# Four combined k-steps instead of three in each middle pair, with the operand-sum scratch moved into the staging tile

A Trainium2 kernel in raw Bass, reviewed for correctness before it was run.

## The reference

~~~python
import math
import jax, jax.numpy as jnp
from jax import lax
import numpy as np
D_MODEL = 2048
BATCH = 1
SEQ = 256
DEPTH = 1
H_A = 8
DQK_A = 128
DV_A = 256
D_A = H_A * DV_A
QK_A = H_A * DQK_A
CHUNK = 64
CONV_K = 4
H_B = 16
D_NOPE = 128
D_ROPE = 64
D_HQK = D_NOPE + D_ROPE
D_VB = 128
D_B = H_B * D_VB
Q_LORA = 512
KV_LORA = 512
Q_BLOCK = 128
ROPE_THETA = 10000.0
EPS = 1e-6
NEG_INF = -1e30
SPLIT_SIZES = (QK_A, QK_A, D_A, D_A, H_A, H_A, D_A, Q_LORA, KV_LORA, D_ROPE, D_B, D_MODEL, D_MODEL)
N_IN = sum(SPLIT_SIZES)
def rms_norm(x, g):
    x32 = x.astype(jnp.float32)
    y = x32 * lax.rsqrt(jnp.mean(x32 * x32, axis=-1, keepdims=True) + EPS)
    return (y * g.astype(jnp.float32)).astype(x.dtype)
def causal_depthwise_conv(x, w):
    s_len = x.shape[1]
    xp = jnp.pad(x, ((0, 0), (CONV_K - 1, 0), (0, 0)))
    out = xp[:, CONV_K - 1:] * w[CONV_K - 1]
    for j in range(CONV_K - 1):
        out = out + xp[:, j:j + s_len] * w[j]
    return out
def rope_tables(positions):
    inv_freq = jnp.exp(-math.log(ROPE_THETA) * jnp.arange(0, D_ROPE, 2, dtype=jnp.float32) / D_ROPE)
    ang = positions.astype(jnp.float32)[..., None] * inv_freq
    return jnp.cos(ang)[:, :, None, :], jnp.sin(ang)[:, :, None, :]
def apply_rope(x, cos, sin):
    x32 = x.astype(jnp.float32)
    x1, x2 = jnp.split(x32, 2, axis=-1)
    return jnp.concatenate([x1 * cos - x2 * sin, x2 * cos + x1 * sin], axis=-1).astype(x.dtype)
def mlstm_chunkwise(q, k, v, i_pre, f_pre):
    b_sz, s_len, n_h, dk = q.shape
    dv = v.shape[-1]
    n_chunks = s_len // CHUNK
    f32 = jnp.float32
    def chunks(t):
        t = t.astype(f32).reshape((b_sz, n_chunks, CHUNK, n_h) + t.shape[3:])
        return jnp.moveaxis(t, (1, 3), (0, 2))
    qc_all = chunks(q) * (dk ** -0.5)
    kc_all = chunks(k)
    vc_all = chunks(v)
    ic_all = chunks(i_pre)
    lf_all = jax.nn.log_sigmoid(chunks(f_pre))
    causal = jnp.tril(jnp.ones((CHUNK, CHUNK), dtype=bool))
    def step(carry, xs):
        c_st, n_st, m_st = carry
        qc, kc, vc, ic, fc = xs
        b = jnp.cumsum(fc, axis=-1)
        g = b[..., -1]
        d = jnp.where(causal, b[..., :, None] - b[..., None, :] + ic[..., None, :], NEG_INF)
        inter = b + m_st[..., None]
        m_i = jnp.maximum(jnp.max(d, axis=-1), inter)
        s = jnp.einsum('bhid,bhjd->bhij', qc, kc) * jnp.exp(d - m_i[..., None])
        decay = jnp.exp(inter - m_i)
        num = jnp.einsum('bhij,bhje->bhie', s, vc) + decay[..., None] * jnp.einsum('bhid,bhde->bhie', qc, c_st)
        den = jnp.sum(s, axis=-1) + decay * jnp.einsum('bhid,bhd->bhi', qc, n_st)
        h = num / jnp.maximum(jnp.abs(den), jnp.exp(-m_i))[..., None]
        w = g[..., None] - b + ic
        m_new = jnp.maximum(g + m_st, jnp.max(w, axis=-1))
        carry_scale = jnp.exp(g + m_st - m_new)
        kw = kc * jnp.exp(w - m_new[..., None])[..., None]
        c_new = carry_scale[..., None, None] * c_st + jnp.einsum('bhjd,bhje->bhde', kw, vc)
        n_new = carry_scale[..., None] * n_st + jnp.sum(kw, axis=-2)
        return (c_new, n_new, m_new), h
    init = (jnp.zeros((b_sz, n_h, dk, dv), f32), jnp.zeros((b_sz, n_h, dk), f32), jnp.zeros((b_sz, n_h), f32))
    _, h_all = lax.scan(step, init, (qc_all, kc_all, vc_all, ic_all, lf_all))
    h_all = jnp.moveaxis(h_all, (0, 2), (1, 3)).reshape(b_sz, s_len, n_h, dv)
    return h_all.astype(v.dtype)
def causal_attention(q, k, v):
    b_sz, s_len, n_h, dq = q.shape
    n_blocks = s_len // Q_BLOCK
    scale = dq ** -0.5
    key_idx = jnp.arange(s_len)
    q_blocks = jnp.moveaxis(q.reshape(b_sz, n_blocks, Q_BLOCK, n_h, dq), 1, 0)
    def one_block(args):
        q_blk, blk_id = args
        q_idx = blk_id * Q_BLOCK + jnp.arange(Q_BLOCK)
        s = jnp.einsum('bqhd,bkhd->bhqk', q_blk, k).astype(jnp.float32) * scale
        s = jnp.where(key_idx[None, :] <= q_idx[:, None], s, NEG_INF)
        p = jax.nn.softmax(s, axis=-1).astype(v.dtype)
        return jnp.einsum('bhqk,bkhd->bqhd', p, v)
    o = lax.map(one_block, (q_blocks, jnp.arange(n_blocks)))
    return jnp.moveaxis(o, 0, 1).reshape(b_sz, s_len, n_h, v.shape[-1])
def hybrid_layer(x, cos, sin, norm_g, w_in, gate_bias, conv_w, mlstm_norm_g, w_a,
                 q_lat_g, kv_lat_g, w_uq, w_ukv, q_norm_g, k_norm_g, w_b, w_out):
    b_sz, s_len, _ = x.shape
    h = rms_norm(x, norm_g)
    proj = jnp.einsum('bsd,dn->bsn', h, w_in)
    offsets = [int(o) for o in np.cumsum(SPLIT_SIZES)[:-1]]
    (q_a, k_a, v_a, o_a, i_a, f_a, z_a, c_q, c_kv, k_r, z_b, g_a, g_b) = jnp.split(proj, offsets, axis=-1)
    qk_a = jax.nn.silu(causal_depthwise_conv(jnp.concatenate([q_a, k_a], axis=-1), conv_w))
    q_a, k_a = jnp.split(qk_a, 2, axis=-1)
    h_a = mlstm_chunkwise(q_a.reshape(b_sz, s_len, H_A, DQK_A),
                          k_a.reshape(b_sz, s_len, H_A, DQK_A),
                          v_a.reshape(b_sz, s_len, H_A, DV_A),
                          i_a + gate_bias[:H_A], f_a + gate_bias[H_A:])
    h_a = rms_norm(h_a, mlstm_norm_g.reshape(H_A, DV_A)).reshape(b_sz, s_len, D_A)
    y_a = jnp.einsum('bsc,cd->bsd', jax.nn.sigmoid(o_a) * h_a * jax.nn.silu(z_a), w_a)
    q_b = jnp.einsum('bsr,rn->bsn', rms_norm(c_q, q_lat_g), w_uq).reshape(b_sz, s_len, H_B, D_HQK)
    kv_b = jnp.einsum('bsr,rn->bsn', rms_norm(c_kv, kv_lat_g), w_ukv).reshape(b_sz, s_len, H_B, D_NOPE + D_VB)
    k_nope, v_b = jnp.split(kv_b, [D_NOPE], axis=-1)
    k_b = jnp.concatenate([k_nope, jnp.broadcast_to(k_r[:, :, None, :], (b_sz, s_len, H_B, D_ROPE))], axis=-1)
    q_b = rms_norm(q_b, q_norm_g)
    k_b = rms_norm(k_b, k_norm_g)
    q_b = jnp.concatenate([q_b[..., :D_NOPE], apply_rope(q_b[..., D_NOPE:], cos, sin)], axis=-1)
    k_b = jnp.concatenate([k_b[..., :D_NOPE], apply_rope(k_b[..., D_NOPE:], cos, sin)], axis=-1)
    o_b = causal_attention(q_b, k_b, v_b).reshape(b_sz, s_len, D_B)
    y_b = jnp.einsum('bsc,cd->bsd', o_b * jax.nn.silu(z_b), w_b)
    y = jax.nn.sigmoid(g_a) * y_a + jax.nn.sigmoid(g_b) * y_b
    return x + jnp.einsum('bsd,de->bse', y, w_out)
def first_inputs(seed: int = 0) -> dict:
    key = jax.random.key(seed)
    ks = jax.random.split(key, 16)
    f32 = jnp.float32
    def nrm(k, shape, scale):
        return jax.random.normal(k, shape, f32) * scale
    x = nrm(ks[0], (BATCH, SEQ, D_MODEL), 1.0)
    positions = (jax.random.randint(ks[1], (BATCH, 1), 0, 1024, dtype=jnp.int32)
                 + jnp.arange(SEQ, dtype=jnp.int32)[None, :])
    norm_g = 1.0 + nrm(ks[2], (DEPTH, D_MODEL), 0.02)
    w_in = nrm(ks[3], (DEPTH, D_MODEL, N_IN), D_MODEL ** -0.5)
    kb1, kb2 = jax.random.split(ks[4])
    gate_bias = jnp.concatenate([nrm(kb1, (DEPTH, H_A), 0.1),
                                 jnp.linspace(3.0, 6.0, H_A, dtype=f32)[None, :] + nrm(kb2, (DEPTH, H_A), 0.1)], axis=-1)
    conv_w = nrm(ks[5], (DEPTH, CONV_K, 2 * QK_A), CONV_K ** -0.5)
    mlstm_norm_g = 1.0 + nrm(ks[6], (DEPTH, D_A), 0.02)
    w_a = nrm(ks[7], (DEPTH, D_A, D_MODEL), D_A ** -0.5)
    q_lat_g = 1.0 + nrm(ks[8], (DEPTH, Q_LORA), 0.02)
    kv_lat_g = 1.0 + nrm(ks[9], (DEPTH, KV_LORA), 0.02)
    w_uq = nrm(ks[10], (DEPTH, Q_LORA, H_B * D_HQK), Q_LORA ** -0.5)
    w_ukv = nrm(ks[11], (DEPTH, KV_LORA, H_B * (D_NOPE + D_VB)), KV_LORA ** -0.5)
    q_norm_g = 1.0 + nrm(ks[12], (DEPTH, D_HQK), 0.02)
    k_norm_g = 1.0 + nrm(ks[13], (DEPTH, D_HQK), 0.02)
    w_b = nrm(ks[14], (DEPTH, D_B, D_MODEL), D_B ** -0.5)
    w_out = nrm(ks[15], (DEPTH, D_MODEL, D_MODEL), D_MODEL ** -0.5)
    return {"x": x, "positions": positions, "norm_g": norm_g, "w_in": w_in, "gate_bias": gate_bias,
            "conv_w": conv_w, "mlstm_norm_g": mlstm_norm_g, "w_a": w_a, "q_lat_g": q_lat_g,
            "kv_lat_g": kv_lat_g, "w_uq": w_uq, "w_ukv": w_ukv, "q_norm_g": q_norm_g,
            "k_norm_g": k_norm_g, "w_b": w_b, "w_out": w_out}
def first_block(x, positions, norm_g, w_in, gate_bias, conv_w, mlstm_norm_g, w_a, q_lat_g,
              kv_lat_g, w_uq, w_ukv, q_norm_g, k_norm_g, w_b, w_out):
    cos, sin = rope_tables(positions)
    for l in range(DEPTH):
        x = hybrid_layer(x, cos, sin, norm_g[l], w_in[l], gate_bias[l], conv_w[l], mlstm_norm_g[l],
                         w_a[l], q_lat_g[l], kv_lat_g[l], w_uq[l], w_ukv[l], q_norm_g[l],
                         k_norm_g[l], w_b[l], w_out[l])
    return x
MIX_WIDTH = D_MODEL
FOURIER_WIDTH = MIX_WIDTH // 2
N_FOURIER_GROUPS = 4
FOURIER_GROUP_DIM = FOURIER_WIDTH // N_FOURIER_GROUPS
ATTN_WIDTH = MIX_WIDTH - FOURIER_WIDTH
HEAD_DIM = 128
N_HEADS = ATTN_WIDTH // HEAD_DIM
WINDOW_DILATIONS = ((128, 1), (512, 4), (2048, 16))
D_FF = 4 * D_MODEL
IN_WIDTH = FOURIER_WIDTH + 3 * ATTN_WIDTH
RMS_EPS = 1e-6
def _rmsnorm(x, g):
    xf = x.astype(jnp.float32)
    inv = lax.rsqrt(jnp.mean(xf * xf, axis=-1, keepdims=True) + RMS_EPS)
    return (xf * inv * g.astype(jnp.float32)).astype(x.dtype)
def _alibi_slopes(n_heads):
    return jnp.asarray(2.0 ** (-8.0 * (np.arange(n_heads) + 1) / n_heads), dtype=jnp.float32)
def _dilated_branch(q, k, v, slopes, dilation, radius):
    B, H, S, Dh = q.shape
    M = S // dilation
    blk = radius
    nb = -(-M // blk)
    Mp = nb * blk
    def to_classes(t):
        return t.reshape(B, H, M, dilation, Dh).transpose(0, 1, 3, 2, 4)
    pad0 = ((0, 0), (0, 0), (0, 0))
    qc = jnp.pad(to_classes(q), pad0 + ((0, Mp - M), (0, 0))).reshape(B, H, dilation, nb, blk, Dh)
    kc = jnp.pad(to_classes(k), pad0 + ((blk, Mp - M + blk), (0, 0))).reshape(B, H, dilation, nb + 2, blk, Dh)
    vc = jnp.pad(to_classes(v), pad0 + ((blk, Mp - M + blk), (0, 0))).reshape(B, H, dilation, nb + 2, blk, Dh)
    kw = jnp.concatenate([kc[:, :, :, :-2], kc[:, :, :, 1:-1], kc[:, :, :, 2:]], axis=4)
    vw = jnp.concatenate([vc[:, :, :, :-2], vc[:, :, :, 1:-1], vc[:, :, :, 2:]], axis=4)
    mq = jnp.arange(nb)[:, None, None] * blk + jnp.arange(blk)[None, :, None]
    mk = jnp.arange(nb)[:, None, None] * blk - blk + jnp.arange(3 * blk)[None, None, :]
    rel = mk - mq
    valid = (jnp.abs(rel) <= radius) & (mk >= 0) & (mk < M)
    dist = (dilation * jnp.abs(rel)).astype(jnp.float32)
    s = jnp.einsum('bhrnqd,bhrnkd->bhrnqk', qc, kw).astype(jnp.float32)
    s = s - slopes[None, :, None, None, None, None] * dist
    s = jnp.where(valid, s, -jnp.inf)
    mx = jnp.max(s, axis=-1, keepdims=True)
    p = jnp.exp(s - mx)
    den = jnp.sum(p, axis=-1)
    o = jnp.einsum('bhrnqk,bhrnkd->bhrnqd', p.astype(v.dtype), vw).astype(jnp.float32) / den[..., None]
    def from_classes(t):
        tail = t.shape[5:]
        t = t.reshape((B, H, dilation, Mp) + tail)[:, :, :, :M]
        t = jnp.moveaxis(t, 2, 3)
        return t.reshape((B, H, S) + tail)
    return from_classes(o), from_classes(mx[..., 0]), from_classes(den)
def _dilated_attention(q, k, v):
    slopes = _alibi_slopes(q.shape[1])
    outs, maxes, dens = [], [], []
    for window, dil in WINDOW_DILATIONS:
        o, m, d = _dilated_branch(q, k, v, slopes, dil, (window // 2) // dil)
        outs.append(o); maxes.append(m); dens.append(d)
    mx = jnp.stack(maxes)
    w = jnp.stack(dens) * jnp.exp(mx - jnp.max(mx, axis=0, keepdims=True))
    o = jnp.sum(w[..., None] * jnp.stack(outs), axis=0) / jnp.sum(w, axis=0)[..., None]
    return o
def _fourier_mix(u, w_f):
    B, S, _ = u.shape
    ug = u.reshape(B, S, N_FOURIER_GROUPS, FOURIER_GROUP_DIM).astype(jnp.float32)
    re = jnp.fft.fft2(ug, axes=(1, 3), norm="ortho").real.astype(u.dtype)
    y = jnp.einsum('bsgc,gce->bsge', re, w_f)
    return y.reshape(B, S, FOURIER_WIDTH)
def second_inputs(seed: int = 0) -> dict:
    key = jax.random.key(seed)
    ks = jax.random.split(key, 10)
    f32 = jnp.float32
    x = jax.random.normal(ks[0], (BATCH, SEQ, D_MODEL), f32)
    norm_mix_g = 1.0 + 0.02 * jax.random.normal(ks[1], (DEPTH, D_MODEL), f32)
    w_in = jax.random.normal(ks[2], (DEPTH, D_MODEL, IN_WIDTH), f32) * D_MODEL ** -0.5
    w_fourier = jax.random.normal(ks[3], (DEPTH, N_FOURIER_GROUPS, FOURIER_GROUP_DIM, FOURIER_GROUP_DIM), f32) * FOURIER_GROUP_DIM ** -0.5
    w_out = jax.random.normal(ks[4], (DEPTH, MIX_WIDTH, D_MODEL), f32) * MIX_WIDTH ** -0.5
    norm_mlp_g = 1.0 + 0.02 * jax.random.normal(ks[5], (DEPTH, D_MODEL), f32)
    w_up = jax.random.normal(ks[6], (DEPTH, D_MODEL, D_FF), f32) * D_MODEL ** -0.5
    w_down = jax.random.normal(ks[7], (DEPTH, D_FF, D_MODEL), f32) * D_FF ** -0.5
    norm_final_g = 1.0 + 0.02 * jax.random.normal(ks[8], (D_MODEL,), f32)
    return {"x": x, "norm_mix_g": norm_mix_g, "w_in": w_in, "w_fourier": w_fourier,
            "w_out": w_out, "norm_mlp_g": norm_mlp_g, "w_up": w_up, "w_down": w_down,
            "norm_final_g": norm_final_g}
def second_block(x, norm_mix_g, w_in, w_fourier, w_out, norm_mlp_g, w_up, w_down, norm_final_g):
    B, S, _ = x.shape
    h = x
    for layer in range(DEPTH):
        u = _rmsnorm(h, norm_mix_g[layer])
        proj = jnp.einsum('bsd,de->bse', u, w_in[layer])
        u_f = proj[..., :FOURIER_WIDTH]
        qkv = proj[..., FOURIER_WIDTH:].reshape(B, S, 3, N_HEADS, HEAD_DIM)
        q = jnp.transpose(qkv[:, :, 0], (0, 2, 1, 3)) * (HEAD_DIM ** -0.5)
        k = jnp.transpose(qkv[:, :, 1], (0, 2, 1, 3))
        v = jnp.transpose(qkv[:, :, 2], (0, 2, 1, 3))
        y_f = _fourier_mix(u_f, w_fourier[layer])
        y_a = _dilated_attention(q, k, v).astype(h.dtype)
        y_a = jnp.transpose(y_a, (0, 2, 1, 3)).reshape(B, S, ATTN_WIDTH)
        y = jnp.concatenate([y_f, y_a], axis=-1)
        h = h + jnp.einsum('bse,ed->bsd', y, w_out[layer])
        u = _rmsnorm(h, norm_mlp_g[layer])
        a = jnp.einsum('bsd,df->bsf', u, w_up[layer])
        a = jnp.square(jax.nn.relu(a))
        h = h + jnp.einsum('bsf,fd->bsd', a, w_down[layer])
    return _rmsnorm(h, norm_final_g)
def setup_inputs(seed=0):
    out = dict(first_inputs(seed))
    for name, value in second_inputs(seed + 1).items():
        if name != "x":
            out[name + "_2"] = value
    return out
def reference(
    x, positions, norm_g, w_in, gate_bias, conv_w, mlstm_norm_g, w_a, q_lat_g, kv_lat_g, w_uq,
    w_ukv, q_norm_g, k_norm_g, w_b, w_out, norm_mix_g_2, w_in_2, w_fourier_2, w_out_2,
    norm_mlp_g_2, w_up_2, w_down_2, norm_final_g_2,
):
    x = first_block(
        x, positions, norm_g, w_in, gate_bias, conv_w, mlstm_norm_g, w_a, q_lat_g, kv_lat_g,
        w_uq, w_ukv, q_norm_g, k_norm_g, w_b, w_out,
    )
    return second_block(
        x, norm_mix_g_2, w_in_2, w_fourier_2, w_out_2, norm_mlp_g_2, w_up_2, w_down_2,
        norm_final_g_2,
    )
_drawn_inputs = setup_inputs
def setup_inputs(seed=0):
    import zlib
    import numpy as np
    out = dict(_drawn_inputs(seed))
    spreads = {}
    factors = {'norm_g': 6.729,
     'mlstm_norm_g': 31.607,
     'q_lat_g': 8.0,
     'kv_lat_g': 8.0,
     'q_norm_g': 8.0,
     'k_norm_g': 8.0,
     'norm_mix_g_2': 19.491,
     'norm_mlp_g_2': 19.856,
     'norm_final_g_2': 7.493}
    for name, (base, spread) in spreads.items():
        noise = np.random.default_rng([zlib.crc32(name.encode()), seed]).standard_normal(out[name].shape)
        drawn = base * np.exp(spread * noise) if base else spread * noise
        out[name] = __import__('jax').numpy.asarray(drawn.astype(out[name].dtype))
    for name, factor in factors.items():
        out[name] = (out[name] * factor).astype(out[name].dtype)
    return out
~~~

## The kernel before

This version passed the check below.

Parts that the change does not touch are left out, as marked.

~~~python
import concourse.bass as bass
from concourse import mybir
from contextlib import ExitStack, contextmanager
import numpy as np
P = 128
TOK, TT = 256, 2
D = 2048
KT = D // P
CW = 512
H_A, DK_A, DV_A = 8, 128, 256
H_B, D_NOPE, D_ROPE, D_HQK = 16, 128, 64, 192
H_2, HD_2 = 8, 128
LORA = 512
FG, FD = 4, 256
N_COS = FD // 2 + 1
N_SLABS = 4
EPS = 1e-6
BIG = 1e30
PIECE = 2 * CW
RING = 4
NORM_FULL = 8
NORM_LORA = 2
NORM_UP = 4
UP_W = 256
UP_CHUNKS = D // UP_W
UNITS = 1 + 4 * (4 + 4 + 8 + 4 + 2 + 8) + 14 + 4 * (4 + 4 + 4) + 4 * 8 + 4 * 4 + 4 * N_SLABS * 8
STEPS = 8
SUM_AT = (1, 2, 4, 5)
PAIRS = 2 * N_SLABS - 1
END_ORDER = (2, 3, 0, 1)
UNITS_MLP = UNITS - N_SLABS * 32
SUM_AT_MID = (1, 3, 5)
UNITS_MID = (155, 171, 219)
PAIRS_MID = len(UNITS_MID)
MID_ORDER = (2, 0, 3, 1)
UNITS_IN = 1 + 4 * 6
PAIRS_IN = 7
GROUPS_IN = (1, 4)
SUM_AT_IN = [(2, 5)] + [(3, 5)] * 4 + [(2, 5)] * 2
ORDER_IN = [(0, 2, 1, 3, 5, 4, 6, 7) if at[0] == 2 else (0, 2, 3, 1, 5, 4, 6, 7) for at in SUM_AT_IN]
def _sum_units():
    units = [UNITS_IN + STEPS * p + i for p in range(PAIRS_IN) for i in SUM_AT_IN[p]]
    units += [f + i for f in UNITS_MID for i in SUM_AT_MID]
    first = [UNITS_MLP + 32 * (q // 2) + 16 + STEPS * (q % 2) for q in range(PAIRS)]
    return units + [f + i for f in first for i in SUM_AT]
SUM_UNITS = _sum_units()
SUMS_IN = 2 * PAIRS_IN
SUMS_MID = PAIRS_MID * len(SUM_AT_MID)
PAIRS_PRE = PAIRS_IN + PAIRS_MID
MS_PRE = len(GROUPS_IN) + SUMS_MID
def _pieces():
    where, first = [], []
    for u in range(UNITS):
        first.append(len(where))
        if u in SUM_UNITS:
            where += [(u, 0, PIECE, False), (u, PIECE, CW, False), (u, 0, PIECE, True), (u, PIECE, PIECE, True)]
        else:
            where += [(u, 0, PIECE, False), (u, PIECE, PIECE, False)]
    return where, first
WHERE, FIRST_PIECE = _pieces()
PIECES = len(WHERE)
DEEP = FIRST_PIECE[UNITS_MLP]
RING_DEEP = RING + 2
def place_of(piece):
    if piece < DEEP:
        return piece % RING
    if piece >= PIECES - RING:
        return piece % RING + RING_DEEP
    n = (piece - DEEP) % RING_DEEP
    return RING + n if n < 2 else (DEEP + n - 2) % RING
CONSTS = {}
PARAMS = {}
def _columns(table, names):
    at = 0
    for name, n in names:
        table[name] = slice(at, at + n)
        at += n
    return at
N_CONSTS = _columns(CONSTS, [("ident", 128), ("attn_mask", 384), ("ml_mask", 256)])
EARLY = {}
N_EARLY = _columns(EARLY, [("tri", 128), ("ones", 128), ("inv_freq", 32)])
N_PARAMS = _columns(PARAMS, [("norm_g", 16), ("ml_g", 16), ("q_lat_g", 4), ("kv_lat_g", 4), ("q_nope_g", 1),
                             ("k_nope_g", 1), ("mix_g", 16), ("mlp_g", 16), ("conv_w", 64), ("gate_b", 16),
                             ("q_rope_g", 64), ("k_rope_g", 64)])
LATENT = ("r0", "v0", "r1", "v1", "k0", "v2", "k1", "v3", "k2", "q0", "k3", "q1", "q2", "q3")
def _latent_groups():
    put = {(c, j): [] for c in range(15) for j in range(8)}
    for c, name in enumerate(LATENT):
        kind, m = name[0], int(name[1])
        later = {"r": (4, 5), "k": (3, 4, 5), "q": (0, 1), "v": ()}[kind]
        for part, n in enumerate(later):
            put[c + 1 + n // 2, n % 2].append((kind, m, part))
    for g, at in enumerate(((8, 0), (9, 0), (13, 0), (13, 1), (14, 0), (14, 1), (14, 3), (14, 4))):
        put[at].append(("a", 0, g))
    return put
LATENT_GROUPS = _latent_groups()
ASIDE = (2, 3, 4)
class Tally:
    def __init__(self):
        self.n, self.reg, self.step = 0, None, 0
    def add(self, k=1):
        self.n += k
    def at(self, ahead=0):
        v = self.n + ahead
        return v if self.reg is None else self.reg * self.step + v
    def cycle(self, period):
        v = self.n // period + 1
        return v if self.reg is None else self.reg * (self.step // period) + v
@contextmanager
def loop(eng, count, steps):
    with eng.Fori(0, count) as i:
        first = {t: t.n for t in steps}
        for t, k in steps.items():
            t.reg, t.step = i, k
        yield i
    for t, k in steps.items():
        assert t.n == first[t] + k, (t.n - first[t], k)
        t.n, t.reg = first[t] + count * k, None
def build(nc, stream, x_in, consts_in, early_in, params_in, pos_in, dft_in, alibi_in, fg_in, wf_in, z_store, ga_store, gb_store,
          out):
    f32, f32r, i32 = mybir.dt.float32, mybir.dt.float32r, mybir.dt.int32
    ALU, ACT, AX = mybir.AluOpType, mybir.ActivationFunctionType, mybir.AxisListType
    MUL, ADD, SUB, MAX, MIN = ALU.mult, ALU.add, ALU.subtract, ALU.max, ALU.min
    ctx = ExitStack()
    with ctx:
        base = 16512
        K = 1024
        def place(name, shape, dt, kb):
            return nc.alloc_sbuf_tensor_at(name, shape, dt, offset=base + int(kb * K))
        raw = place("raw", [P, RING, 2 * PIECE], f32, 0)
        w_hi = place("w_hi", [P, RING, PIECE], f32r, 32)
        w_lo = place("w_lo", [P, RING, PIECE], f32r, 48)
        a_both = place("a_both", [P, KT, 2, TOK], f32r, 64)
        a_hi, a_lo = a_both[:, :, 0, :], a_both[:, :, 1, :]
        nat = place("nat", [P, TT, D], f32, 96)
        qk_t = place("qk_t", [P, 2 * H_A, TOK], f32, 112)
        v_a = place("v_a", [P, TT, H_A, DV_A + 1], f32, 128)
        lat_hi = place("lat_hi", [P, 8, TOK], f32r, 144.25)
        lat_lo = place("lat_lo", [P, 8, TOK], f32r, 152.25)
        z1 = place("z1", [P, TT, D], f32, 160.25)
        z2 = place("z2", [P, TT, D], f32, 176.25)
        scr = place("scr", [P, D], f32, 160.25)
        small = place("small", [P, TOK], f32, 170.25)
        qn_t = place("qn_t", [P, H_B, TOK], f32, 112)
        kn_t = place("kn_t", [P, H_B, TOK], f32, 128)
        yb = place("yb", [P, TT, D], f32, 144.25)
        qr_t = place("qr_t", [P, H_B // 2, TOK], f32, 160.25)
        kr_t = place("kr_t", [P, H_B // 2, TOK], f32, 168.25)
        v_b = place("v_b", [P, TT, D], f32, 176.25)
        xs_hi = place("xs_hi", [P, 2, 4, P], f32r, 144.25)
        xs_lo = place("xs_lo", [P, 2, 4, P], f32r, 148.25)
        joined = place("joined", [P, 4, CW], f32, 152.25)
        w_sum_vo = place("w_sum_vo", [P, 2, 2 * PIECE], f32, 160.25)
        w_sum_z = place("w_sum_z", [P, 2, 2 * PIECE], f32, 176.25)
        x_whole = place("x_whole", [P, CW], f32, 188.25)
        xs = place("xs", [P, 4, P], f32, 190.25)
        ga = place("ga", [P, TT, D], f32, 112)
        gb = place("gb", [P, TT, D], f32, 128)
        x_of = {"r0": place("x_r0", [P, TT, CW], f32, 64), "r1": place("x_r1", [P, TT, CW], f32, 72),
                "k0": place("x_k0", [P, TT, CW], f32, 80), "k2": place("x_k2", [P, TT, CW], f32, 76),
                "q0": place("x_q0", [P, TT, CW], f32, 72), "q1": place("x_q1", [P, TT, CW], f32, 76),
                "q2": place("x_q2", [P, TT, CW], f32, 92), "q3": place("x_q3", [P, TT, CW], f32, 88)}
        roped_of = [place("roped0", [P, TT, CW], f32, 68), place("roped1", [P, TT, CW], f32, 76)]
        shared_of = [place(f"shared{m}", [P, TT, 4 * D_ROPE], f32, kb) for m, kb in enumerate((84, 86, 84, 86))]
        rope_b = place("rope_b", [P, TT, CW], f32, 84)
        sq_odd = place("sq_odd", [P, TT, CW], f32, 88)
        sq_last = place("sq_last", [P, TT, CW], f32, 92)
        cos_g = place("cos_g", [P, TT, D_ROPE], f32, 94)
        sin_g = place("sin_g", [P, TT, D_ROPE], f32, 94.5)
        dft = place("dft", [P, 2, 3 * FD], f32, 112)
        wf = place("wf", [P, FG, 2, FD], f32, 118)
        g_sb = place("g_sb", [P, 2, 2, FD], f32, 126)
        cos_part = place("cos_part", [P, 2, N_COS], f32, 130)
        re_sb = place("re_sb", [P, 2, FD], f32, 134)
        y2 = place("y2", [P, TT, H_2 * HD_2], f32, 136)
        q2_t = place("q2_t", [P, H_2, TOK], f32, 144.25)
        k2_t = place("k2_t", [P, H_2, TOK], f32, 152.25)
        v2 = place("v2", [P, TT, H_2 * HD_2], f32, 160.25)
        uf = place("uf", [P, TT, FG * FD], f32, 168.25)
        alibi = place("alibi", [P, H_2, 2 * TOK], f32, 176.25)
        m_hi = place("m_hi", [P, KT, TOK], f32r, 112)
        m_lo = place("m_lo", [P, KT, TOK], f32r, 128)
        w_sum_mid = place("w_sum_mid", [P, 2, 2 * PIECE], f32, 160.25)
        mid_whole = place("mid_whole", [P, CW], f32, 168.25)
        mid_s = place("mid_s", [P, 4, P], f32, 170.25)
        mid_hi = [place(f"mid_hi{i}", [P, 4, P], f32r, 176.25 + 4 * i) for i in range(len(SUM_AT_MID))]
        mid_lo = [place(f"mid_lo{i}", [P, 4, P], f32r, 178.25 + 4 * i) for i in range(len(SUM_AT_MID))]
        w_hi_end = place("w_hi_end", [P, RING, PIECE], f32r, 64)
        w_lo_end = place("w_lo_end", [P, RING, PIECE], f32r, 80)
        w_hi_deep = place("w_hi_deep", [P, 2, PIECE], f32r, 144.25)
        w_lo_deep = place("w_lo_deep", [P, 2, PIECE], f32r, 152.25)
        ms_at = [160.25 + 4 * i for i in range(3)] + [190.25]
        ms_hi = [place(f"ms_hi{i}", [P, 4, P], f32r, ms_at[i]) for i in range(len(SUM_AT))]
        ms_lo = [place(f"ms_lo{i}", [P, 4, P], f32r, ms_at[i] + 2) for i in range(len(SUM_AT))]
        ms = place("ms", [P, 4, P], f32, 172.25)
        w_sum = place("w_sum", [P, 2, 2 * PIECE], f32, 174.25)
        fg = place("fg", [P, D], f32, 174.25)
        hi_places = [w_hi[:, i, :] for i in range(RING)] + [w_hi_deep[:, i, :] for i in range(2)]
        hi_places += [w_hi_end[:, i, :] for i in range(RING)]
        lo_places = [w_lo[:, i, :] for i in range(RING)] + [w_lo_deep[:, i, :] for i in range(2)]
        lo_places += [w_lo_end[:, i, :] for i in range(RING)]
        e_at = 180.25
        early = place("early", [P, N_EARLY], f32, e_at)
        mrow = place("mrow", [8, 2, P + TOK], f32, e_at + 2)
        sm = place("sm", [P, TT, 80], f32, e_at + 5)
        tmp = place("tmp", [P, TT, 32], f32, e_at + 6)
        f_nat = place("f_nat", [P, TT, 8], f32, e_at + 7)
        lf = place("lf", [P, TT, 8], f32, e_at + 7.25)
        at = 192.25
        cst = place("cst", [P, N_CONSTS], f32, at)
        at += N_CONSTS * 4 / K
        par = place("par", [P, N_PARAMS], f32, at)
        at += N_PARAMS * 4 / K
        at = -(-at * K // 32) * 32 / K
        stg = place("stg", [P, TT, CW], f32, at)
        stg2 = place("stg2", [P, TT, CW], f32, at + 4)
        at += 8
        drain = {2: stg2[:, 1, :], 3: stg[:, 0, :], 0: stg2[:, 0, :], 1: stg[:, 1, :]}
        joined_mid = {0: stg2[:, 0, :], 2: stg2[:, 1, :], 1: stg[:, 0, :], 3: stg[:, 1, :]}
        x_of["k1"] = x_of["k3"] = stg
        squares_of = {"r0": stg2, "r1": sq_odd, "k0": stg2, "k1": sq_odd, "k2": stg2, "q0": sq_odd, "k3": stg2,
                      "q1": sq_odd, "q2": stg2, "q3": sq_last}
        def little(name, shape, dt=f32):
            nonlocal at
            n = 1
            for s in shape[1:]:
                n *= s
            t = place(name, shape, dt, at)
            at += -(-n * 4 // 32) * 32 / K
            return t
        neg_half = little("neg_half", [P, 32])
        pick = little("pick", [P, 8], f32r)
        e_warm = pick[:, 0:1]
        kr = little("kr", [P, TT, 64])
        cos = little("cos", [P, TT, 32])
        sin = little("sin", [P, TT, 32])
        k_even = place("k_even", [P, TOK], f32, at)
        m_parts = little("m_parts", [P, TOK], f32r)
        a_nat = little("a_nat", [P, TT, 8])
        expm = little("expm", [P, TT, 8])
        pos_i = little("pos_i", [P, TT], i32)
        pos_f = little("pos_f", [P, TT])
        ss1 = little("ss1", [P, TT])
        ms1 = little("ms1", [P, TT])
        inv1 = little("inv1", [P, TT])
        ss_l = little("ss_l", [P, 2, TT])
        ms_l = little("ms_l", [P, 2, TT])
        inv_l = little("inv_l", [P, 2, TT])
        ml_ss = little("ml_ss", [P, TT])
        ml_r = little("ml_r", [P, TT])
        ml_t = little("ml_t", [P, TT])
        ml_ms = little("ml_ms", [P, TT])
        ml_f = little("ml_f", [P, TT])
        ss_kr = little("ss_kr", [P, TT])
        ss_q = little("ss_q", [P, TT, H_B])
        ss_qr = little("ss_qr", [P, TT, H_B])
        inv_q = little("inv_q", [P, TT, H_B])
        ss_k = little("ss_k", [P, TT, 4])
        inv_k = little("inv_k", [P, TT, 4])
        nmax = little("nmax", [P, 2, TT])
        nb = little("nb", [P, 2, TT])
        den = little("den", [P, 2, TT])
        rden = little("rden", [P, TT])
        ss2 = little("ss2", [P, TT, 4])
        inv2 = little("inv2", [P, TT])
        inv3 = little("inv3", [P, TT])
        inv3_sq = little("inv3_sq", [P, TT])
        inv3_neg = little("inv3_neg", [P, TT])
        inv4 = little("inv4", [P, TT])
        k_rot = (k_even[:, :], cst[:, CONSTS["ml_mask"]])
        assert base + at * K <= nc.sbuf_usable_end, (at, nc.sbuf_usable_end)
        def psum(name, shape=(P, 512)):
            return ctx.enter_context(nc.psum_tensor(name, list(shape), f32))
        proj_all = psum("proj", (P, 4, 512))
        proj = [proj_all[:, i, :] for i in range(4)]
        tbank = [psum(f"tbank{i}") for i in range(2)]
        bank_a = psum("bank_a")
        bank_b = psum("bank_b")
        parts = (tbank + [bank_a, bank_b], proj)
        parts_in = ([bank_a, bank_b] + tbank, proj)
        x_banks = tbank + [proj[2], proj[3], bank_a, bank_b] + tbank
        ident = cst[:, CONSTS["ident"]]
        def w_sums(i):
            if i < 2 * 5:
                return w_sum_vo[:, i % 2, :]
            if i < SUMS_IN:
                return w_sum_z[:, i % 2, :]
            if i < SUMS_IN + SUMS_MID:
                return w_sum_mid[:, (i - SUMS_IN) % len(SUM_AT_MID) % 2, :]
            return w_sum[:, i % 2, :]
        def par_c(name, i=0):
            s = PARAMS[name]
            return par[:, s.start + i:s.start + i + 1]
        def sem(name):
            return ctx.enter_context(nc.semaphore(name))
        first_half = sem("first_half")
        raw_landed = [sem(f"raw_landed{i}") for i in range(RING)]
        w_rounded = sem("w_rounded")
        w_rest = sem("w_rest")
        w_used = sem("w_used")
# ... lines 301 to 393 left out
        GATED_IN = 2 + 8 + 8
# ... lines 395 to 495 left out
        def _(pe):
# ... lines 497 to 622 left out
            def stg_slot(j, n, by=by_dve, at=(1, 2)):
                if j == 1:
                    pe.wait_ge(staged, n)
                if j in at:
                    group(from_nat(stg, at.index(j)), by)
            for i in range(1, 4):
                project(a_hi, a_lo, slot=lambda j: stg_slot(j, i, at=(1, 3)))
# ... lines 630 to 767 left out
            def probs_b(h):
                pe.wait_ge(p_ready, h + 1)
                group(lambda b: stg[:, h % 2, b * P:(b + 1) * P], by_act, n=3)
                return by_act.n
            def values_b(h, n):
# ... lines 773 to 810 left out
            def pair_mid(m):
# ... lines 812 to 814 left out
                for step in range(STEPS):
                    if step == SUM_AT_MID[0]:
                        pe.wait_ge(proj_read, chunk.at() * 2)
                    if step in SUM_AT_MID:
                        i = SUM_AT_MID.index(step)
                        sum_step(2 * step, whole, mixed, a_hi, a_lo, mid_hi[i], mid_lo[i],
                                 len(GROUPS_IN) + len(SUM_AT_MID) * m + i + 1, i == 0, i == len(SUM_AT_MID) - 1)
                    elif step == STEPS - 1:
                        end_step(2 * step, whole, a_hi, a_lo, MID_ORDER)
# ... lines 824 to 849 left out
            def probs_2(h):
                pe.wait_ge(p_ready, H_B + h + 1)
                group(lambda b: stg[:, h % 2, b * P:(b + 1) * P], by_act)
                return by_act.n
            def values_2(h, n):
# ... lines 855 to 1025 left out
        def _(act):
            piece, done, chunk, tr, seq = Tally(), Tally(), Tally(), Tally(), Tally()
            sums = Tally()
            A = nc.scalar.activation
# ... lines 1030 to 1114 left out
            def stage(inv, n):
                for t, b in enumerate(banks()):
                    last = A(stg[:, t, :], b[:, :], ACT.Copy, scale=inv[:, t:t + 1])
                    last.then_inc(proj_read, 1)
                act.wait_ge(proj_read, chunk.at() * 2)
# ... lines 1120 to 1143 left out
            def take_o(p, n):
                act.wait_ge(whole_added, 4 * (p + 1))
                for t in range(TT):
                    if n == 0:
                        act.wait_ge(gated, tiles.at(2))
                        A(stg[:, t, :], joined[:, 2 * t, :], ACT.Sigmoid, scale=inv1[:, t:t + 1]).then_inc(proj_read, 1)
                    else:
                        A(stg2[:, t, :], joined[:, 2 * t + 1, :], ACT.Sigmoid, scale=inv1[:, t:t + 1]).then_inc(sig, 1)
                if n:
                    tiles.add(2)
            def take_z(p, n):
                act.wait_ge(whole_added, 4 * (p + 1))
                for t in range(TT):
                    act.wait_ge(gated, tiles.at(2))
                    A((stg, stg2)[n][:, t, :], joined[:, 2 * t + n, :], ACT.Sigmoid, scale=inv1[:, t:t + 1]).then_inc(sig, 1)
                tiles.add(2)
            def take(p, n):
# ... lines 1161 to 1187 left out
            for i in range(2):
# ... lines 1189 to 1197 left out
                for t in range(TT):
                    square_sum(stg2[:, t, :], stg[:, t, :], ss_l[:, i, t:t + 1])
            for h in range(H_A):
                def slot(j, h=h):
# ... lines 1202 to 1206 left out
                    if j == 4:
                        act.wait_ge(ml_o, h + 1)
                        for t, b in enumerate((bank_b, bank_a)):
                            A(stg[:, t, 0:DV_A], b[:, 0:DV_A], ACT.Square, accum_out=ml_ss[:, t:t + 1]).then_inc(ml_q, 1)
                pieces(slot=slot)
                dst = z2 if h < 4 else z1
# ... lines 1213 to 1259 left out
            def heads_b(n):
# ... lines 1261 to 1266 left out
                if odd and h + 1 < H_B:
                    h += 1
                    act.wait_ge(b_ready, h + 1)
                    s = stg[:, h % 2, :]
                    A(s[:, 0:P], s[:, 0:P], ACT.Exp, bias=nb[:, h % 2, 0:1], scale=inv_q[:, 0, h:h + 1],
                      accum_out=den[:, h % 2, 0:1])
# ... lines 1273 to 1319 left out
            def round_mid(m, j):
                i = j - 3
                if 0 <= i < len(SUM_AT_MID):
                    act.wait_ge(ms_summed, len(GROUPS_IN) + len(SUM_AT_MID) * m + i + 1)
                    A(mid_hi[i][:, :, :], mid_s[:, :, :], ACT.Copy).then_inc(ms_rounded, 1)
            def pair_mid(m, inner):
                for step in range(STEPS):
                    def slot(j):
                        inner(step, j)
                        if step == SUM_AT_MID[-1] + 1 and j == 0:
                            act.wait_ge(w_used, done.at(RING))
                            if m == 0:
                                act.wait_ge(gated, GATED_IN + 2)
                            act.wait_ge(sumsq, sums.at())
                            A(joined_mid[0], proj[0][:, :], ACT.Copy).then_inc(m_copied, 1)
                    pieces(4 if step in SUM_AT_MID else 2, slot=slot)
                chunk.add(2)
            act.wait_ge(g_in[0], 16)
# ... lines 1338 to 1348 left out
            def pair_gates(step, j):
                plain = [s for s in range(STEPS) if s not in SUM_AT_MID]
                if step in plain[:2] and j < 2:
                    gates(1 + plain.index(step), j)
# ... lines 1353 to 1398 left out
            def heads_2(n):
# ... lines 1400 to 1404 left out
                if odd and h + 1 < H_2:
                    h += 1
                    act.wait_ge(b_ready, H_B + h + 1)
                    s = stg[:, h % 2, :]
                    for t in range(TT):
                        last = A(s[:, t * TOK:(t + 1) * TOK], s[:, t * TOK:(t + 1) * TOK], ACT.Exp,
# ... lines 1411 to 1482 left out
            def pair(q):
                for step in range(STEPS):
                    def slot(j):
                        if q % 2 == 0 and step == 0 and j == 0:
                            round_hidden(UP_CHUNKS - 1)
                        if step == SUM_AT[-1] and j == 2:
# ... lines 1489 to 1495 left out
                            A(drain[0], m, ACT.Copy, scale=inv3_sq[:, 0:1]).then_inc(mixed_scaled, 1)
                            A(stg[:, 0, :], m, ACT.Copy).then_inc(m_copied, 1)
                    if step == STEPS - 1:
                        drain_whole(q)
# ... lines 1500 to 1503 left out
            for n in range(N_SLABS):
                for c in range(UP_CHUNKS):
# ... lines 1506 to 1520 left out
                    b = proj_all[:, 2 * (chunk.n % 2):2 * (chunk.n % 2) + 2, TOK:2 * TOK]
                    A(stg[:, c % 2, :].rearrange("p (f t) -> p f t", f=2), b, ACT.Copy).then_inc(crossed, 1)
                    chunk.add()
                pair(2 * n)
# ... lines 1525 to 1546 left out
        def _(dve):
            piece, done, chunk, tr, seq, his = (Tally() for _ in range(6))
            V = nc.vector
# ... lines 1550 to 1750 left out
            def take_o(n):
# ... lines 1752 to 1754 left out
                for t in range(TT):
                    tiles.add()
                    dve.wait_ge(sig, tiles.at())
                    chain(V.tensor_tensor(stg2[:, t, :], stg2[:, t, :], stg[:, t, :], MUL))
                    V.scalar_tensor_tensor(nat[:, t, i * CW:(i + 1) * CW], joined[:, 2 * t + 1, :], inv1[:, t:t + 1],
                                           stg2[:, t, :], MUL, MUL).then_inc(gated, 1)
                    dve.wait_ge(gated, tiles.at(2))
                    dve.sem_inc(proj_read, 1)
            def take_z(n):
                i = (tiles.n - 8) // 2
                for t in range(TT):
                    tiles.add()
                    dve.wait_ge(sig, tiles.at())
                    V.scalar_tensor_tensor(z1[:, t, i * CW:(i + 1) * CW], joined[:, 2 * t + n, :], inv1[:, t:t + 1],
                                           (stg, stg2)[n][:, t, :], MUL, MUL).then_inc(gated, 1)
                    dve.wait_ge(gated, tiles.at(2))
                    dve.sem_inc(proj_read, 1)
# ... lines 1772 to 1940 left out
                for kind, m, part in LATENT_GROUPS[c, j]:
                    if kind == "a":
                        low(a_hi, a_lo, 2 * part, "ml_g", 2 * part, [bank_b] if part in ASIDE else tbank)
                        aside.add(part in ASIDE)
                    else:
                        tr.add()
            def finish_head(h, n, dst, gate):
                dve.wait_ge(o_done, n + 1)
                chain(V.reciprocal(rden[:, :], den[:, h % 2, :]))
                for t in range(TT):
                    o, b = dst[:, t, h * P:(h + 1) * P], bank_b[:, t * P:(t + 1) * P]
                    if gate:
                        last = V.scalar_tensor_tensor(o, b, rden[:, t:t + 1], o, MUL, MUL)
                    else:
                        last = V.tensor_scalar(o, b, rden[:, t:t + 1], None, MUL)
                last.then_inc(o_read, 1)
            def turn_tail(j, g=None):
                if 1 <= j <= 6:
                    low(a_hi, a_lo, 2 * (j - 1), g, 2 * (j - 1))
            def turn_head(j, g=None):
                if 2 <= j <= 3:
                    low(a_hi, a_lo, 2 * (j + 4), g, 2 * (j + 4))
            def heads_b(n):
                h, odd = divmod(n, 2)
                if not odd:
                    if h >= 0:
                        tr.add()
                    h += 1
                    if h == H_B:
                        return
                    s = stg[:, h % 2, 0:384]
                    dve.wait_ge(s_done, h + 1)
                    if h > 1:
                        dve.wait_ge(o_done, h - 1)
                    V.tensor_tensor(s, bank_a[:, 0:384], cst[:, CONSTS["attn_mask"]], ADD).then_inc(s_read, 1)
                    dve.wait_ge(s_read, h + 1)
                    V.tensor_reduce(nmax[:, h % 2, 0:1], s[:, 0:P], AX.X, MAX, negate=True).then_inc(dve_seq, 1)
                    seq.add()
                    chain(V.tensor_reduce(nmax[:, h % 2, 1:2], s[:, P:384], AX.X, MAX, negate=True))
                    if h % 4 == 0:
                        dve.wait_ge(pow_done, (14, 16, 17, 18)[h // 4])
                    V.tensor_tensor(nb[:, h % 2, :], nmax[:, h % 2, :], inv_q[:, :, h], MUL).then_inc(b_ready, 1)
                elif h >= 0:
                    if h % 4 == 0:
                        dve.wait_ge(yb_in[h // 4], 16)
                    finish_head(h, h, yb, True)
            for c in range(len(LATENT)):
                def slot(j, c=c):
                    latent_slot(c, j)
                    if c == 13:
                        heads_b(j - 2)
                pieces(NORM_LORA, slot=slot)
                if LATENT[c][0] == "v":
                    m = int(LATENT[c][1])
                    if m == 0:
                        dve.wait_ge(z_out, 16 * 6)
                    dve.wait_ge(proj_read, chunk.n * 2)
                    V.tensor_scalar(v_b[:, 0, m * CW:(m + 1) * CW], banks()[0][:, :], inv_l[:, 1, 0:1], None,
                                    MUL).then_inc(proj_read, 1)
                else:
                    chunk.add()
            for c in range(4):
                def slot(j, c=c):
                    if c == 0:
                        latent_slot(14, j)
                    heads_b(8 * c + j)
                    if c == 3:
                        turn_tail(j)
                pieces(slot=slot)
                chunk.add()
            def sums_mid(m, j):
                i, n = j - 3, len(SUM_AT_MID)
                at = len(GROUPS_IN) + n * m
                if 1 <= i <= n:
                    dve.wait_ge(ms_rounded, at + i)
                    V.tensor_tensor(mid_lo[i - 1][:, :, :], mid_s[:, :, :], mid_hi[i - 1][:, :, :].bitcast(f32),
                                    SUB).then_inc(ms_rest, 1)
                if 0 <= i < n:
                    g = SUM_AT_MID[i]
                    dve.wait_ge(ms_rest, at + i)
                    chain(V.tensor_tensor(mid_whole[:, :].rearrange("p (a b) -> p a b", a=2),
                                          a_hi[:, 2 * g:2 * g + 2, :].bitcast(f32),
                                          a_lo[:, 2 * g:2 * g + 2, :].bitcast(f32), ADD))
                    x = mid_whole[:, :].rearrange("p (b c) -> p b c", b=4)
                    V.tensor_tensor(mid_s[:, 0, :], x[:, 0, :], x[:, 1, :], ADD)
                    chain(V.tensor_tensor(mid_s[:, 1, :], x[:, 1, :], x[:, 3, :], SUB))
                    chain(V.tensor_tensor(mid_s[:, 2, :], x[:, 3, :], mid_s[:, 0, :], SUB))
                    V.tensor_tensor(mid_s[:, 3, :], x[:, 2, :], mid_s[:, 2, :], ADD).then_inc(ms_summed, 1)
            def join_mid(m, part):
                mixed, s = proj, joined_mid
                if part == 0:
                    dve.wait_ge(m_copied, PAIRS_IN + m + 1)
                    chain(V.tensor_tensor(s[2], mixed[2][:, :], s[0], ADD))
                    V.tensor_tensor(s[1], mixed[1][:, :], s[2], ADD).then_inc(dve_seq, 1)
                    seq.add()
                else:
                    chain(V.tensor_tensor(s[2], mixed[3][:, :], s[2], ADD))
                    V.tensor_tensor(s[3], mixed[1][:, :], s[2], ADD).then_inc(part_read, 1)
                    dve.wait_ge(part_read, 5 * (PAIRS_IN + m) + 1)
                    dve.sem_inc(proj_read, 4)
            def whole_ready(m, i):
                if i < 3:
                    dve.wait_ge(part_done, 3 * (PAIRS_IN + m) + i + 1)
                else:
                    dve.wait_ge(w_used, done.at(RING + 2))
            def pair_mid(m, inner, end):
                for step in range(STEPS):
                    def slot(j):
                        inner(step, j)
                        if step == SUM_AT_MID[-1] + 1:
                            join_mid(m, j)
                            if j == 1:
                                inner(STEPS, 0)
                    if step == STEPS - 1:
                        end()
                    pieces(4 if step in SUM_AT_MID else 2, slot=slot)
                chunk.add(2)
            def gate_a(c):
                for t in range(TT):
                    y = nat[:, t, c * CW:(c + 1) * CW]
                    dve.wait_ge(sig, 8 + 8 + 4 * c + 2 * t + 2)
                    V.tensor_tensor(y, y, ga[:, t, c * CW:(c + 1) * CW], MUL).then_inc(dve_seq, 1)
                    seq.add()
            def gate_b(c):
                for t, b in enumerate(banks()):
                    cols = slice(c * CW, (c + 1) * CW)
                    y = nat[:, t, cols]
                    V.tensor_tensor(stg2[:, t, :], b[:, :], gb[:, t, cols], MUL).then_inc(proj_read, 1)
                    dve.wait_ge(proj_read, chunk.at(-1) * 2 + t + 1)
                    dve.wait_ge(dve_seq, seq.at())
                    V.tensor_tensor(y, y, stg2[:, t, :], ADD).then_inc(gated, 1)
            def end_gates():
                whole = parts_in[0]
                dve.wait_ge(dve_seq, seq.at())
                for i, o in enumerate(MID_ORDER):
                    t, n = divmod(o, 2)
                    cols = slice((1 + n) * CW, (2 + n) * CW)
                    s, y = joined_mid[o], nat[:, t, cols]
                    whole_ready(0, i)
                    V.tensor_tensor(s, whole[o][:, :], s, SUB if o in (1, 2) else ADD).then_inc(part_read, 1)
                    dve.wait_ge(part_read, 5 * PAIRS_IN + 2 + i)
                    chain(V.tensor_tensor(s, s, gb[:, t, cols], MUL))
                    V.tensor_tensor(y, y, s, ADD).then_inc(gated, 1)
            def first_gates(j):
                turn_head(j)
                sums_mid(0, j)
            def pair_gates(step, j):
                plain = [s for s in range(STEPS) if s not in SUM_AT_MID]
                if step == plain[1] and j == 1:
                    gate_a(1)
                if step == STEPS:
                    gate_a(2)
            def last_gates(j):
                turn_tail(j)
                if j == 7:
                    gate_a(3)
            pieces(slot=first_gates)
            gate_a(0)
            gate_b(0)
            pair_mid(0, pair_gates, end_gates)
            pieces(slot=last_gates)
            gate_b(3)
            def add_chunk(c, other):
                for t, b in enumerate(banks()):
# ... lines 2105 to 2152 left out
            def heads_2(n):
                h, odd = divmod(n, 2)
                if not odd:
# ... lines 2156 to 2160 left out
                    n = H_B + h
                    s = stg[:, h % 2, :]
                    if h == 0:
                        dve.wait_ge(alibi_in_s, 16)
# ... lines 2165 to 2229 left out
            def add_mixed(q, part):
                mixed, n1 = parts[1 - q % 2], 2 * (q % 2)
                out = lambda t, n: nat[:, t, (n1 + n) * CW:(n1 + n + 1) * CW]
                u, w = stg[:, 0, :], stg[:, 1, :]
                if part == 0:
                    dve.wait_ge(w_used, done.at(RING + 4))
# ... lines 2236 to 2278 left out
            for n in range(N_SLABS):
                for c in range(UP_CHUNKS):
# ... lines 2281 to 2300 left out
                    V.tensor_tensor(s.rearrange("p (f t) -> p f t", f=2), b,
                                    stg[:, c % 2, :].rearrange("p (f t) -> p f t", f=2), ADD).then_inc(proj_read, 2)
                    chunk.add()
                    dve.wait_ge(proj_read, chunk.at() * 2)
# ... lines 2305 to 2345 left out
def _around_pair(w):
    return [_units(w[:, :CW]), _pair_units(w[:, CW:3 * CW], SUM_AT_MID), _units(w[:, 3 * CW:])]
def _stream(i):
    s = np.cumsum([0, 1024, 1024, 2048, 2048, 8, 8, 2048, 512, 512, 64, 2048, 2048, 2048])
# ... lines 2350 to 2418 left out
def kernel(**inputs):
# ... lines 2420 to 2437 left out
    ap = {n: nc.dram_tensor(n, a.shape, mybir.dt.from_np(a.dtype), kind="ExternalInput").ap() for n, a in arrays.items()}
    stores = [nc.dram_tensor(n, (P, TT, D), f32, kind="Internal").ap() for n in ("z_store", "ga_store", "gb_store")]
    out = nc.dram_tensor("out", (TOK, D), f32, kind="ExternalOutput").ap()
# ... lines 2441 to 2444 left out
~~~

## The change

Each of the three middle projection pairs (units 155, 171 and 219) forms block sums for some of its eight k-steps, so that those steps need fewer products. The change raises these steps from 1, 3, 5 to 1, 2, 4, 5, the pattern the MLP pairs already use. A fourth pair of `mid_hi`/`mid_lo` tiles is placed, and the scratch `mid_whole`/`mid_s` moves from the space of `w_sum_mid` into the two halves of `stg`. Piece, sum and semaphore counts follow from `SUM_AT_MID`.

~~~diff
--- before.py
+++ after.py
@@ -28,9 +28,9 @@
 SUM_AT = (1, 2, 4, 5)
 PAIRS = 2 * N_SLABS - 1
 END_ORDER = (2, 3, 0, 1)
 UNITS_MLP = UNITS - N_SLABS * 32
-SUM_AT_MID = (1, 3, 5)
+SUM_AT_MID = (1, 2, 4, 5)
 UNITS_MID = (155, 171, 219)
 PAIRS_MID = len(UNITS_MID)
 MID_ORDER = (2, 0, 3, 1)
 UNITS_IN = 1 + 4 * 6
@@ -180,10 +180,8 @@
         alibi = place("alibi", [P, H_2, 2 * TOK], f32, 176.25)
         m_hi = place("m_hi", [P, KT, TOK], f32r, 112)
         m_lo = place("m_lo", [P, KT, TOK], f32r, 128)
         w_sum_mid = place("w_sum_mid", [P, 2, 2 * PIECE], f32, 160.25)
-        mid_whole = place("mid_whole", [P, CW], f32, 168.25)
-        mid_s = place("mid_s", [P, 4, P], f32, 170.25)
         mid_hi = [place(f"mid_hi{i}", [P, 4, P], f32r, 176.25 + 4 * i) for i in range(len(SUM_AT_MID))]
         mid_lo = [place(f"mid_lo{i}", [P, 4, P], f32r, 178.25 + 4 * i) for i in range(len(SUM_AT_MID))]
         w_hi_end = place("w_hi_end", [P, RING, PIECE], f32r, 64)
         w_lo_end = place("w_lo_end", [P, RING, PIECE], f32r, 80)
@@ -216,8 +214,9 @@
         stg2 = place("stg2", [P, TT, CW], f32, at + 4)
         at += 8
         drain = {2: stg2[:, 1, :], 3: stg[:, 0, :], 0: stg2[:, 0, :], 1: stg[:, 1, :]}
         joined_mid = {0: stg2[:, 0, :], 2: stg2[:, 1, :], 1: stg[:, 0, :], 3: stg[:, 1, :]}
+        mid_whole, mid_s = stg[:, 0, :], stg[:, 1, :].rearrange("p (b c) -> p b c", b=4)
         x_of["k1"] = x_of["k3"] = stg
         squares_of = {"r0": stg2, "r1": sq_odd, "k0": stg2, "k1": sq_odd, "k2": stg2, "q0": sq_odd, "k3": stg2,
                       "q1": sq_odd, "q2": stg2, "q3": sq_last}
         def little(name, shape, dt=f32):
@@ -2017,12 +2016,12 @@
                                     SUB).then_inc(ms_rest, 1)
                 if 0 <= i < n:
                     g = SUM_AT_MID[i]
                     dve.wait_ge(ms_rest, at + i)
-                    chain(V.tensor_tensor(mid_whole[:, :].rearrange("p (a b) -> p a b", a=2),
+                    chain(V.tensor_tensor(mid_whole.rearrange("p (a b) -> p a b", a=2),
                                           a_hi[:, 2 * g:2 * g + 2, :].bitcast(f32),
                                           a_lo[:, 2 * g:2 * g + 2, :].bitcast(f32), ADD))
-                    x = mid_whole[:, :].rearrange("p (b c) -> p b c", b=4)
+                    x = mid_whole.rearrange("p (b c) -> p b c", b=4)
                     V.tensor_tensor(mid_s[:, 0, :], x[:, 0, :], x[:, 1, :], ADD)
                     chain(V.tensor_tensor(mid_s[:, 1, :], x[:, 1, :], x[:, 3, :], SUB))
                     chain(V.tensor_tensor(mid_s[:, 2, :], x[:, 3, :], mid_s[:, 0, :], SUB))
                     V.tensor_tensor(mid_s[:, 3, :], x[:, 2, :], mid_s[:, 2, :], ADD).then_inc(ms_summed, 1)
~~~

## The check

The check is the build for the chip, then a run in the instruction-level simulator with its race detector on. The run must end, and the outputs must be finite and agree with the reference within bounds. The ways it can end:

A. it passes
B. a data race: two accesses to the same memory (SBUF, PSUM or DRAM) that nothing orders, a PSUM bank conflict among them
C. a semaphore race: a wait that different increments can meet, or an increment or clear that is not ordered with a wait and can change what the wait sees
D. deadlock or hang: instructions wait on each other for ever, whether the build finds the cycle, the simulator stops, or the run times out
E. NaN or inf turns up in an output or on the way
F. wrong values: finite, but they differ from the reference by more than the check allows
G. a read of memory that was never written or still holds another tile's data, or an access out of bounds
H. the build refuses the kernel: no space, an operand or instruction that the hardware rules do not allow, or a check of the builder such as low-precision accumulation
I. the chip stops the program with an error

## The review, before the run

**Why the scratch moves.** `w_sum_mid` covers 160.25–176.25 KiB, so its second slot is 168.25–176.25. The old scratch at 168.25 and 170.25 lay inside that slot. The second sum now belongs to unit 157 instead of 158, and unit 157 can land once unit 153 (j = 4, 5 of the preceding chunk) leaves the raw ring. The scratch is now live through j = 7, so the old address would have collided. `stg` removes the overlap.

**`stg` as scratch, first pair.** The last attention reader is PE's `probs_b(15)`. DVE runs `finish_head(15)` at `heads_b(31)` (c = 3, j = 7) and waits `o_done` for 16. ACT's exponentials precede that through `p_ready`. DVE first writes `mid_whole` at j = 3 of the next chunk, so this is ordered.

**`stg` as scratch, second and third pairs.** `end_gates` uses `stg` through `joined_mid[1]` and `[3]` on DVE. `gate_b(3)` then waits on `dve_seq` before the next sums. `heads_2` should close through the same `finish_head`, and its output must be transposed before tiles 12–15. No shown ACT use of `stg` falls in these chunks.

**Scratch handshake.** At j = 3..6 DVE makes sum i = j−3 and ACT's `round_mid` waits `ms_summed`. At j = 4..7 DVE waits `ms_rounded` for `at + i`, writes `mid_lo[i-1]`, then waits `ms_rest` before overwriting. Eight slots hold all four sums, the last `mid_lo` at j = 7. Totals are 2 + 4m + i + 1 on all engines, and `MS_PRE` becomes 14. `join_mid` reuses `stg` at step 6, after DVE saw the last `ms_rounded`.

**Operands.** Groups 1, 2, 4, 5 read tiles 2–5 and 8–11. For the first two pairs `turn_tail` finishes tiles 0–11 in the chunk before, so there none is early.

**New tiles.** `mid_hi[3]` is 188.25–190.25 and `mid_lo[3]` 190.25–192.25, ending where `cst` begins. They alias the tails of `v_b` and `alibi`; those readers finish before `ms_summed`. The `alibi` load already had to wait for the last sum step, still step 5. `w_used` waits at step 6 cover reuse in the next pair.

**Gates.** `plain` becomes [0, 3, 6, 7]. ACT runs `gates(1)` at step 0 and `gates(2)` at step 3. DVE's `gate_a(1)` at step 3 needs `sig` up to 24, already issued, and `gate_a(2)` still follows the step 6 join. No cycle appears.

**Ring.** Each pair gains two pieces, so `DEEP` and `PIECES` shift by 6. `place_of` and `FIRST_PIECE` are computed, and the ring continues for any remainder modulo 4. Stream layout uses the same `SUM_AT_MID`.

**Shapes.** Both scratch names are now access patterns. Slicing and `rearrange` on such patterns already occur elsewhere, for example `stg[:, c % 2, :].rearrange(...)`.

**Numerics.** One more combined step adds a little cancellation. The MLP pairs already use four of eight, though attention logits after the second pair are sharp.

**Least trusted place.** Reuse of the `w_sum_mid` slots is the weak point. Before, slot 0 went from step 1 to step 5, four units apart. Now the slots go 1→4 and 2→5, three units apart, so the producer of the sums must be ordered after the readers of the sum two back. That producer is in omitted lines. The MLP pairs have exactly this spacing with `w_sum[:, i % 2, :]`, and `w_sums(i)` takes one index over all phases. A common wait is therefore likely.

Chances: A 67%, B 16%, C 3%, D 4%, E 1%, F 5%, G 2%, H 2%, I 0%.

Forecast: A

## The result

The version passed the check. It also gave the right result on a Trainium2 chip.

## An earlier try

An earlier version of this change read memory that it had not written, or went out of bounds:

~~~text
RuntimeError: Attempt to read data for sbuf tensor mid_s_111 (id: 68) accessed memory that's potentially conflicting with
  - w_sum_mid_109 (line 129, 
~~~

From that version to this one:

~~~diff
--- before.py
+++ after.py
@@ -175,20 +175,18 @@
         y2 = place("y2", [P, TT, H_2 * HD_2], f32, 136)
         q2_t = place("q2_t", [P, H_2, TOK], f32, 144.25)
         k2_t = place("k2_t", [P, H_2, TOK], f32, 152.25)
         v2 = place("v2", [P, TT, H_2 * HD_2], f32, 160.25)
         uf = place("uf", [P, TT, FG * FD], f32, 168.25)
         alibi = place("alibi", [P, H_2, 2 * TOK], f32, 176.25)
         m_hi = place("m_hi", [P, KT, TOK], f32r, 112)
         m_lo = place("m_lo", [P, KT, TOK], f32r, 128)
         w_sum_mid = place("w_sum_mid", [P, 2, 2 * PIECE], f32, 160.25)
-        mid_whole = place("mid_whole", [P, CW], f32, 168.25)
-        mid_s = place("mid_s", [P, 4, P], f32, 170.25)
         mid_hi = [place(f"mid_hi{i}", [P, 4, P], f32r, 176.25 + 4 * i) for i in range(len(SUM_AT_MID))]
         mid_lo = [place(f"mid_lo{i}", [P, 4, P], f32r, 178.25 + 4 * i) for i in range(len(SUM_AT_MID))]
         w_hi_end = place("w_hi_end", [P, RING, PIECE], f32r, 64)
         w_lo_end = place("w_lo_end", [P, RING, PIECE], f32r, 80)
         w_hi_deep = place("w_hi_deep", [P, 2, PIECE], f32r, 144.25)
         w_lo_deep = place("w_lo_deep", [P, 2, PIECE], f32r, 152.25)
         ms_at = [160.25 + 4 * i for i in range(3)] + [190.25]
         ms_hi = [place(f"ms_hi{i}", [P, 4, P], f32r, ms_at[i]) for i in range(len(SUM_AT))]
         ms_lo = [place(f"ms_lo{i}", [P, 4, P], f32r, ms_at[i] + 2) for i in range(len(SUM_AT))]
@@ -211,18 +209,19 @@
         at += N_CONSTS * 4 / K
         par = place("par", [P, N_PARAMS], f32, at)
         at += N_PARAMS * 4 / K
         at = -(-at * K // 32) * 32 / K
         stg = place("stg", [P, TT, CW], f32, at)
         stg2 = place("stg2", [P, TT, CW], f32, at + 4)
         at += 8
         drain = {2: stg2[:, 1, :], 3: stg[:, 0, :], 0: stg2[:, 0, :], 1: stg[:, 1, :]}
         joined_mid = {0: stg2[:, 0, :], 2: stg2[:, 1, :], 1: stg[:, 0, :], 3: stg[:, 1, :]}
+        mid_whole, mid_s = stg[:, 0, :], stg[:, 1, :].rearrange("p (b c) -> p b c", b=4)
         x_of["k1"] = x_of["k3"] = stg
         squares_of = {"r0": stg2, "r1": sq_odd, "k0": stg2, "k1": sq_odd, "k2": stg2, "q0": sq_odd, "k3": stg2,
                       "q1": sq_odd, "q2": stg2, "q3": sq_last}
         def little(name, shape, dt=f32):
             nonlocal at
             n = 1
             for s in shape[1:]:
                 n *= s
             t = place(name, shape, dt, at)
@@ -2012,22 +2011,22 @@
                 i, n = j - 3, len(SUM_AT_MID)
                 at = len(GROUPS_IN) + n * m
                 if 1 <= i <= n:
                     dve.wait_ge(ms_rounded, at + i)
                     V.tensor_tensor(mid_lo[i - 1][:, :, :], mid_s[:, :, :], mid_hi[i - 1][:, :, :].bitcast(f32),
                                     SUB).then_inc(ms_rest, 1)
                 if 0 <= i < n:
                     g = SUM_AT_MID[i]
                     dve.wait_ge(ms_rest, at + i)
-                    chain(V.tensor_tensor(mid_whole[:, :].rearrange("p (a b) -> p a b", a=2),
+                    chain(V.tensor_tensor(mid_whole.rearrange("p (a b) -> p a b", a=2),
                                           a_hi[:, 2 * g:2 * g + 2, :].bitcast(f32),
                                           a_lo[:, 2 * g:2 * g + 2, :].bitcast(f32), ADD))
-                    x = mid_whole[:, :].rearrange("p (b c) -> p b c", b=4)
+                    x = mid_whole.rearrange("p (b c) -> p b c", b=4)
                     V.tensor_tensor(mid_s[:, 0, :], x[:, 0, :], x[:, 1, :], ADD)
                     chain(V.tensor_tensor(mid_s[:, 1, :], x[:, 1, :], x[:, 3, :], SUB))
                     chain(V.tensor_tensor(mid_s[:, 2, :], x[:, 3, :], mid_s[:, 0, :], SUB))
                     V.tensor_tensor(mid_s[:, 3, :], x[:, 2, :], mid_s[:, 2, :], ADD).then_inc(ms_summed, 1)
             def join_mid(m, part):
                 mixed, s = proj, joined_mid
                 if part == 0:
                     dve.wait_ge(m_copied, PAIRS_IN + m + 1)
                     chain(V.tensor_tensor(s[2], mixed[2][:, :], s[0], ADD))
~~~

## Which parts matter

Each of these was run through the same check:

- the change without its part at lines 32 to 32 (from `SUM_AT_MID = (1, 3, 5)`) of the kernel before: passed the check
- the change without its part at lines 184 to 185 (from `mid_whole = place("mid_whole", [P, CW], f32, 168.25)`) of the kernel before: passed the check

## Why

The version passed, and three runs bear on it directly. Four sums with the old scratch address failed, four sums with the scratch in `stg` passed, and three sums with the scratch in `stg` passed too.

**Scratch and `w_sum_mid`.** `w_sum_mid` starts at 160.25 KiB and has two slots of 8 KiB, so slot 1 is 168.25–176.25. The old `mid_whole` (168.25) and `mid_s` (170.25) lay inside slot 1. `w_sums` picks the slot by `(i - SUMS_IN) % len(SUM_AT_MID) % 2`. With steps 1, 3, 5 slot 1 belongs to step 3; with 1, 2, 4, 5 it belongs first to step 2.

For the first pair that moves slot 1 from unit 158 to unit 157. A chunk has four units of two pieces, so units 151–154 are j = 0..7 of the chunk before. With a raw ring of four, unit 157 follows unit 153, while 158 follows 154.

Three sums read `mid_s` last at j = 6; four sums read it until j = 7. The old step order kept the two apart and the new order does not. The earlier try stopped on this overlap: a read of `mid_s_111` "potentially conflicting with" `w_sum_mid_109`. The producer's waits are left out, so the exact interleaving is inferred.

**`stg` as scratch.** `finish_head(15)` waits `dve.wait_ge(o_done, n + 1)` for 16 before the chunk in which `sums_mid(0, j)` first writes at j = 3. Within the chunk, DVE waits `ms_rounded` for `at + i` before reading `mid_hi`, then `ms_rest` for `at + i` before overwriting the scratch. At j = 7 it has seen the fourth rounding and issues its own last read of `mid_s`; `join_mid`, later on the same engine, takes `stg` at step 6 only behind the `chain` on `s[2]`. The run without the line-32 part shows that the move passes the check with three sums as well.

**Dead declarations.** The run that kept the two old `place` lines passed because `mid_whole, mid_s = stg[:, 0, :], ...` binds both names again later. It tests nothing about the old addresses in use.

**Counts.** The sum indices 2 + 4m + i + 1 use `len(SUM_AT_MID)` in PE, ACT and DVE. `SUMS_MID` becomes 12, `MS_PRE` 14, and `DEEP` moves by 6 pieces. `place_of` computes from `DEEP`. The first MLP sum becomes index 26 instead of 23, so it starts in slot 0 of `w_sum`; its unit is 248, well after the last middle pair ends at 226.

**Inputs and new tiles.** The sums read tiles 2–5 and 8–11, which for the first pair `turn_tail` makes one chunk earlier; the calls of `sums_mid` for the other pairs are left out. `mid_hi[3]` and `mid_lo[3]` end at 192.25, exactly where `cst` begins. A fifth pair at this stride would overwrite `cst` (not run).

**Not settled.** The slots of `w_sum_mid` are now reused after three units (1→4, 2→5) rather than four. No race was reported, but the lines that order it are left out. The same holds for the wait of the `alibi` load and for the margin in accuracy.

## On a chip

The version also gave the right result on a Trainium2 chip, though one run does not meet every timing. The Trainium skill's page "VectorE: DVE Perf Modes" reports stale reads between consecutive Vector instructions without a semaphore; here `chain` stands before the reads of `mid_s[:, 0, :]` and `mid_s[:, 2, :]` that depend on it, though its body is not shown.

## The review in hindsight

The forecast was right, and the deciding step was its first paragraph. It placed the old scratch inside slot 1 of `w_sum_mid`, moved that slot from unit 158 to unit 157, and said "the old address would have collided". The earlier try failed on exactly this pair of tensors. The paragraph on the scratch handshake then closed the new home with `ms_rounded` and `ms_rest`.

Two points were thinner than they read. "`gate_b(3)` then waits on `dve_seq` before the next sums" does not by itself cover the last read of `stg` in `end_gates`, because that instruction increments `gated`. What helps is that `gate_a(3)` is issued later on the same engine and increments `dve_seq` before that wait.

The reuse of `w_sum_mid` after three units was rightly named the weakest place, but it was closed by likeness to the MLP pairs and not by a line. The changed starting slot of `w_sum` (index 26 instead of 23) was not worked out; the runs show no harm from it.

## What to carry to other kernels

When a step list is made denser, work out again which buffer slot each step uses and how early its producer may run; scratch overlaid on a slot may have been safe only through the old spacing. Compare the last read of the scratch, which also moves when a sum is added, with the first moment that the slot can be filled. When a run leaves out one part of a change, check whether the names in that part are bound again later: such a run may test nothing.
